# A change to a kernel

A Trainium2 kernel in raw Bass. Each change is traced through the code before it is run; then its result is given, and at the end why.

## The inputs

From the reference program:

~~~python
D_MODEL = 1024
BATCH = 1
SEQ = 256
DEPTH = 1
SB_HEADS = 8
SB_HEAD_DIM = 64
SB_WIDTH = SB_HEADS * SB_HEAD_DIM
SB_BLOCK = 128
POOL_WINDOWS = (2, 4, 8, 16)
POOL_GROUPS = 4
POOL_GROUP_DIM = 64
POOL_WIDTH = POOL_GROUPS * POOL_GROUP_DIM
GM_GROUPS = 4
GM_GROUP_DIM = 64
GM_WIDTH = GM_GROUPS * GM_GROUP_DIM
GM_CHUNK = 128
N_BRANCH = 3
D_FF = 4 * D_MODEL
RMS_EPS = 1e-6
IN_SIZES = (SB_WIDTH, SB_WIDTH, SB_WIDTH, POOL_WIDTH, GM_WIDTH, GM_WIDTH, N_BRANCH * D_MODEL)
D_IN = sum(IN_SIZES)
IN_SPLITS = tuple(int(s) for s in np.cumsum(IN_SIZES)[:-1])
DEPTH_2 = 2
N_MIXERS = 2
N_CONV_LAYERS = (DEPTH_2 + 1) // 2
N_ATTN_LAYERS = DEPTH_2 // 2
N_HEADS = 16
HEAD_DIM = D_MODEL // N_HEADS
MOBA_BLOCK = 256
MOBA_TOP_K = 3
Q_CHUNK = 64
CONV_WIDTH = 31
D_FF_2 = 4 * D_MODEL
N_MOD = 6
EPS = 1e-6
_drawn_inputs = setup_inputs
def setup_inputs(seed=0):
    out = dict(first_inputs(seed))
    for name, value in second_inputs(seed + 1).items():
        if name != "x":
            out[name + "_2"] = value
    return out
def setup_inputs(seed=0):
    import zlib
    import numpy as np
    out = dict(_drawn_inputs(seed))
    spreads = {}
    factors = {'gm_gain': 4.664,
     'b_spatial': 3.01,
     'mix_norm_g_2': 3.805,
     'conv_b_in_2': 8.0,
     'conv_dw_b_2': 8.0,
     'conv_ln_g_2': 4.692,
     'conv_ln_b_2': 8.0,
     'conv_b_out_2': 8.0,
     'attn_q_norm_g_2': 8.0,
     'attn_k_norm_g_2': 8.0}
    for name, (base, spread) in spreads.items():
        noise = np.random.default_rng([zlib.crc32(name.encode()), seed]).standard_normal(out[name].shape)
        drawn = base * np.exp(spread * noise) if base else spread * noise
        out[name] = __import__('jax').numpy.asarray(drawn.astype(out[name].dtype))
    for name, factor in factors.items():
        out[name] = (out[name] * factor).astype(out[name].dtype)
    return out
~~~

## The kernel

This version passes the check below. Parts that the changes do not touch are left out, as marked.

~~~python
from contextlib import ExitStack
import numpy as np
import concourse.bass as bass
from concourse import mybir
ALU = mybir.AluOpType
ACT = mybir.ActivationFunctionType
AX = mybir.AxisListType
F32 = mybir.dt.float32
F32R = mybir.dt.float32r
I32 = mybir.dt.int32
P = 128
SEQ = 256
TT = SEQ // P
D = 1024
KT = D // P
# ... lines 16 to 20 left out
SB_HEADS = 8
AT_HEADS = 16
TAPS = 31
PAD = TAPS - 1
SCALE = HD ** -0.5
NEG = -1e30
FAR = -3e37
WINDOWS = (2, 4, 8, 16)
U_Q, U_K, U_V, U_PU, U_GV, U_GATE = 0, 2, 4, 6, 8, 9
U_BR = 21
U_OUT = 25
U_MLP = (29, 73, 121)
U_CIN, U_COUT = 61, 69
U_QKV, U_WO = 105, 117
N_UNITS = 153
C_ID, C_ONE, C_TRI, C_M01, C_KEEP, C_NEG, C_DIST, C_SEL, C_END = 0, 128, 256, 384, 512, 640, 768, 1152, 1184
PARAMS = {}
_at = 0
for _name, _n in (("g_mix_pre", 8), ("g_ff_pre", 8), ("mix_g", 16), ("mlp_g", 16), ("conv_b_in", 16),
                  ("conv_dw_b", 8), ("conv_ln_g", 8), ("conv_ln_b", 8), ("pool_scale", 2), ("c", 8)):
    PARAMS[_name] = (_at, _n)
    _at += _n
N_MISC = _at
PARAMS["ada_b"] = (128, 96)
TAP_GROUPS = 8
CH = 32
STRIPS = P // CH
# ... lines 48 to 53 stand in the diff
    c = np.zeros((P, C_END), np.float32)
    i = np.arange(P)
    c[:, C_ID:C_ID + P] = np.eye(P)
    c[:, C_ONE:C_ONE + P] = 1.0
    c[:, C_TRI:C_TRI + P] = i[:, None] > i[None, :]
    c[:, C_M01:C_M01 + P] = i[:, None] < i[None, :]
    c[:, C_KEEP:C_KEEP + P] = i[:, None] <= i[None, :]
    c[:, C_NEG:C_NEG + P] = np.where(i[:, None] < i[None, :], 0.0, NEG)
    near = np.where(i[None, :] <= i[:, None], i[None, :] - i[:, None], FAR)
    c[:, C_DIST:C_DIST + P] = near
    c[:, C_DIST + P:C_DIST + 2 * P] = i[None, :] - i[:, None] - P
    c[:, C_DIST + 2 * P:C_SEL] = near
    c[:, C_SEL:] = i[:, None] % CH == np.arange(CH)[None, :]
    inv = np.zeros((P, 2, SEQ), np.float32)
    t = np.arange(SEQ) + 1.0
    for g, w in enumerate(WINDOWS):
        inv[HD * (g % 2):HD * (g % 2) + HD, g // 2] = 1.0 / np.minimum(t, float(w))
    return c, inv.reshape(P, 2 * SEQ)
def build_kernel(nc, x, w_in, w_pool, pool_scale, gm_gain, w_spatial, b_spatial, w_br_sb, w_br_pool,
                 w_br_gm, w_out, g_mix_pre, g_mix_post, g_ff_pre, g_ff_post, w_ff_in, w_ff_out,
                 c_2, ada_w_2, ada_b_2, mix_norm_g_2, mlp_norm_g_2, conv_w_in_2, conv_b_in_2,
                 conv_dw_2, conv_dw_b_2, conv_ln_g_2, conv_ln_b_2, conv_w_out_2, conv_b_out_2,
                 attn_w_qkv_2, attn_q_norm_g_2, attn_k_norm_g_2, attn_w_o_2, mlp_w1_2, mlp_w2_2,
                 consts, inv_count, out):
    ctx = ExitStack()
    with ctx:
        size = [(nc.sbuf_base + 63) // 64 * 64]
# ... lines 81 to 97 left out
        hTh = place("hTh", [P, KT, SEQ], F32R)
        hTl = place("hTl", [P, KT, SEQ], F32R)
        hid_area = area("hid", 16384)
        cst = place("cst", [P, C_END])
        pcol = place("pcol", [P, N_PCOL])
        modT = place("modT", [P, 96])
        cond = place("cond", [P, 16])
        stat = place("stat", [P, 352])
        zero_r = place("zero_r", [P, P], F32R)
        qk_gain = place("qk_gain", [P, 2])
        ada_area = area("ada", 16384)
        row_area = area("rows", 12288)
        acc_area = area("acc", 2048)
        big = area("big", 33600)
        assert size[0] <= nc.sbuf_usable_end
        hidh = hid_area("hidh", 0, [P, 8, SEQ], F32R)
        hidl = hid_area("hidl", 8192, [P, 8, SEQ], F32R)
        ada_raw = ada_area("ada_raw", 0, [P, 2, 4, 512])
        ada_acc = acc_area("ada_acc", 0, [P, 512])
        pool_mean = acc_area("pool_mean", 0, [P, 2, SEQ])
        row_a = row_area("row_a", 0, [P, D])
        row_b = row_area("row_b", 4096, [P, D])
        row_c = row_area("row_c", 8192, [P, D])
        junk_act = big("junk_act", 1024, [P, TT, 2, 512])
        junk_dve = big("junk_dve", 9216, [P, 512])
        row_s = big("row_s", 11264, [P, SEQ])
        y_tmp = big("y_tmp", 12288, [P, D])
        relu = big("relu", 16384, [P, 4 * SEQ])
        sqr = big("sqr", 20480, [P, 4 * SEQ])
# ... lines 127 to 133 stand in the diff
        kT = big("kT", 28672, [P, 4, SEQ])
        gv_sq = big("gv_sq", 16384, [P, SEQ])
        gm_row = big("gm_row", 20480, [P, SEQ])
        vS = ada_area("vS", 0, [P, TT, 512])
        sbt = ada_area("sbt", 4096, [P, 2, 3, 384])
        gt = ada_area("gt", 4096, [P, 3, 512])
        gv = ada_area("gv", 13312, [P, TT, SEQ])
        wpd = big("wpd", 21504, [P, 2, P])
        wsT = row_area("wsT", 0, [P, 4, P])
        pp = row_area("pp", 2048, [P, 2, 16 + SEQ])
        pa = row_area("pa", 4224, [P, 2, 16 + SEQ])
        pb = row_area("pb", 6400, [P, 2, 16 + SEQ])
        gu = row_area("gu", 8576, [P, 2, SEQ])
        bsp = row_area("bsp", 10624, [P, 2, P])
        inv = big("inv", 22528, [P, 2, SEQ])
        u_pad = big("u_pad", 0, [P, 2, 2, U_COLS])
        taps4 = big("taps4", 4608, [P, 3, 2, STRIPS, REP_COLS])
        cmean = big("cmean", 32064, [P, SEQ])
        cacc = hid_area("cacc", 0, [P, KT, SEQ])
        cxc = hid_area("cxc", 8192, [P, KT, SEQ])
        cvar = hid_area("cvar", 14336, [P, SEQ])
        ctmp = hid_area("ctmp", 15360, [P, SEQ])
        csg = row_area("csg", 4096, [P, 2, 2, SEQ])
        cshift = row_area("cshift", 4096, [P, SEQ])
        crstd = row_area("crstd", 5120, [P, SEQ])
        dw_sel = ada_area("dw_sel", 8192, [P, 2, TAP_GROUPS, STRIPS, CH])
        mid_acc = [hid_area("mid_acc0", 8192, [P, 512]), ada_acc]
        Qs = big("Qs", 0, [P, TT, D])
        Ks = big("Ks", 8192, [P, TT, D])
        Vs = big("Vs", 16384, [P, TT, D])
        aS = hid_area("aS", 0, [P, 4, 2, 384])
        aT = big("aT", 24576, [P, 2, 2, 384])
        qT2 = ada_area("qT2", 0, [P, KT, SEQ])
        kT2 = ada_area("kT2", 8192, [P, KT, SEQ])
        ps = ctx.enter_context(nc.psum_tensor("ps", [P, 8, 512], F32))
        ident = cst[:, C_ID:C_ID + P]
# ... lines 170 to 176 left out
        def par(name, j=0, n=1):
            at = PARAMS[name][0] + j
            return pcol[:, at:at + n]
# ... lines 180 to 205 left out
        dve_chain = sem("dve_chain")
# ... lines 207 to 259 left out
        glu_sig = sem("glu_sig")
        u_ok = sem("u_ok")
        dw_in = sem("dw_in")
# ... lines 263 to 265 left out
        sel_made = sem("sel_made")
        conv_pe = sem("conv_pe")
# ... lines 268 to 315 left out
        def load(sp, n, src, j=None):
# ... lines 317 to 323 left out
        def unit_w(pe, u, j, act_h, act_l, k0, bank, first, nk=4):
# ... lines 325 to 328 left out
            for k4 in range(0, nk, 4):
                for ct in range(UNIT // nk // P):
                    o = ps[:, bank + ct // 2, (ct % 2) * SEQ:(ct % 2 + 1) * SEQ]
                    c = slice(ct * P, (ct + 1) * P)
                    for k in range(k4, k4 + 4):
                        mm(pe, o, wh[:, k, c], act_h[:, k0 + k], first and k == 0 and ct % 2 == 0)
# ... lines 335 to 378 left out
        def unit_x(pe, u, j, act_h, act_l, k0, outs, first, nk=4, cols=512, final=False, need=None, tail=None):
# ... lines 380 to 392 left out
            if tail is not None:
                products(outs(0, 0), 0, slice(0, cols), first).then_inc(tile0_done, 1)
                products(outs(1, 0)[:, 0:SEQ], 1, slice(0, SEQ), first).then_inc(tile1_half, 1)
# ... lines 396 to 398 left out
            for tt in range(TT):
                for c in range(parts):
                    last = products(outs(tt, c), tt, slice(c * cols, (c + 1) * cols), first,
# ... lines 402 to 436 left out
        def x_transposes(pe, norm, ks, tt):
            for k in ks:
                o = tr_bank(k, NORM_BANKS[norm])[:, tt * P:(tt + 1) * P]
                last = nc.tensor.transpose(o, X[:, tt, k * P:(k + 1) * P], ident)
                if k % 2 and tt == TT - 1:
                    last.then_inc(tr_done, 1)
        def row_of_rstd(pe, norm):
            pe.wait_ge(rstd_ok, norm + 1)
            for tt in range(TT):
                last = nc.tensor.matmul(ps[:, ROW_BANK[norm], tt * P:(tt + 1) * P],
                                        rstd_col(0, tt).broadcast_to([P, P]), ident, start=True, stop=True)
# ... lines 448 to 476 left out
        def hT_act(act, norm, bias=None):
# ... lines 478 to 480 left out
            for k in range(KT):
                if norm == 0 and 1 <= k < KT - 1:
# ... lines 483 to 493 left out
        def hT_dve(dve, norm, b, scale, bias=None):
# ... lines 495 to 500 left out
            for kk in range(KT):
                k = kk + 1
                if k < KT:
# ... lines 504 to 506 left out
                dve.wait_ge(whole_made, 8 * norm + kk + 1)
                dve.wait_ge(hT_hi, 8 * b + kk + 1)
                if bias is None:
                    ins = nc.vector.tensor_tensor(hTl[:, kk], whole[:, kk], hTh[:, kk].bitcast(F32),
                                                  ALU.subtract)
                else:
                    ins = nc.vector.scalar_tensor_tensor(out=hTl[:, kk], in0=whole[:, kk], scalar=bias(kk),
                                                         in1=hTh[:, kk].bitcast(F32), op0=ALU.add,
                                                         op1=ALU.subtract)
                ins.then_inc(hT_lo, 1)
                if norm == 0 and k < KT:
                    first_lo_dve(dve, k)
        links = {"dve": 0, "act": 0, "pool": 0}
        def link(dve, ins):
            links["dve"] += 1
            ins.then_inc(dve_chain, 1)
            dve.wait_ge(dve_chain, links["dve"])
# ... lines 524 to 531 left out
        def rsqrt(dve, y, ss, v, a, n, ss2=None):
            if ss2 is None:
                link(dve, nc.vector.tensor_scalar(a, ss, 1.0 / n, EPS, ALU.mult, ALU.add))
            else:
                link(dve, nc.vector.scalar_tensor_tensor(out=a, in0=ss, scalar=EPS, in1=ss2, op0=ALU.add,
                                                         op1=ALU.add))
# ... lines 538 to 541 left out
            link(dve, nc.vector.tensor_scalar(y.bitcast(I32), y.bitcast(I32), -1.0, RSQRT_MAGIC,
                                              ALU.mult, ALU.add))
            for _ in range(3):
                link(dve, nc.vector.tensor_tensor(a, y, y, ALU.mult))
                link(dve, nc.vector.tensor_tensor(a, a, v, ALU.mult))
                link(dve, nc.vector.scalar_tensor_tensor(out=y, in0=a, scalar=1.5, in1=y, op0=ALU.add,
# ... lines 548 to 570 left out
        def first_sum_dve(dve, post, tt):
            nc.vector.tensor_scalar(first_col(post, tt), ss_col(post, 0, tt), EPS, None,
                                    ALU.add).then_inc(first_sums, 1)
# ... lines 574 to 576 left out
        def half_mean_dve(dve, root, post, tt):
            dve.wait_ge(first_sums, root + tt + 1)
            link(dve, nc.vector.tensor_scalar(half_col(post, tt), ss_col(post, 1, tt), first_col(post, tt), -0.5,
                                              ALU.add, ALU.mult))
        def newton_dve(dve, root, post, tt):
# ... lines 582 to 586 left out
            link(dve, nc.vector.scalar_tensor_tensor(out=y, in0=a, scalar=1.5, in1=y, op0=ALU.add, op1=ALU.mult))
# ... lines 588 to 629 left out
        def norm_dve(dve, norm, scale=None, between=lambda: None, scales=lambda: None):
# ... lines 631 to 641 left out
            else:
                dve.wait_ge(ss_act, SS_BEFORE[norm] + 4)
                dve.wait_ge(first_sums, root + 1)
                nc.vector.scalar_tensor_tensor(out=first_col(0, 1), in0=ss_col(0, 0, 1), scalar=EPS,
                                               in1=PART_SS, op0=ALU.add, op1=ALU.add).then_inc(first_sums, 1)
# ... lines 647 to 651 left out
            link(dve, nc.vector.tensor_tensor(v, ss_col(0, 1, 0, TT), first_col(0, 0, TT), ALU.add))
# ... lines 653 to 660 left out
            nc.vector.scalar_tensor_tensor(out=y, in0=a, scalar=1.5, in1=y, op0=ALU.add,
# ... lines 662 to 664 left out
        def stay_warm(n, bank=7, by=None):
            for _ in range(n):
                nc.tensor.matmul(ps[:, bank, 0:P], ident if by is None else by, ident if by is None else by,
                                 start=True, stop=True)
        def norm_pe(pe, norm, between=None):
            early, late = range(KT // 2), range(KT // 2, KT)
            if norm == 0:
                for tt in range(TT):
                    pe.wait_ge(x_in[tt], 16)
                    x_transposes(pe, norm, range(KT), tt)
# ... lines 675 to 724 left out
        def post_dve(dve, which, last, row):
# ... lines 726 to 729 left out
            def update(tt, c, done):
                x = halves(X, tt)[c]
                nc.vector.scalar_tensor_tensor(out=x, in0=y_half(tt, c), scalar=rstd_col(1, tt), in1=x,
                                               op0=ALU.mult, op1=ALU.add).then_inc(done, 1)
# ... lines 734 to 749 left out
        def gated_dve(dve, which, last, row, scale=None, base=0, between=lambda: None):
            for tt, c in QUARTERS[:3]:
# ... lines 752 to 754 left out
                nc.vector.tensor_tensor(x, x, y, ALU.add).then_inc((x_half, x_ver)[c], 1)
# ... lines 756 to 761 left out
            nc.vector.tensor_tensor(x, x, y, ALU.add).then_inc(x_part, 1)
# ... lines 763 to 766 left out
            nc.vector.tensor_tensor(x, x, y, ALU.add).then_inc(x_ver, 1)
# ... lines 768 to 778 left out
        def keep_row(dve, number, biases, row, half):
# ... lines 780 to 782 left out
            nc.vector.tensor_tensor(r, ps[:, 7], r, ALU.add).then_inc(ada_kept, 1)
# ... lines 784 to 789 left out
        def keep_four(dve):
            dve.wait_ge(ada_cols, FOUR + 1)
            nc.vector.tensor_tensor(modT[:, 0:16], ps[:, 7, 0:16], ada_bT[:, 0:16], ALU.add).then_inc(ada_kept, 1)
# ... lines 793 to 795 left out
        def mlp_pe(pe, m):
# ... lines 797 to 804 left out
            def first(u, j, kept):
# ... lines 806 to 816 left out
            def two_chunks(i, sums):
                n, s = 8 * i + (u0 + 2), u0 + 2
                first(n, s, 2 * i + (7 * m + 1))
# ... lines 820 to 822 left out
                first(n + 4, s + 4, 2 * i + (7 * m + 2))
# ... lines 824 to 834 left out
            first(n, n, 7 * m + 7)
# ... lines 836 to 909 left out
        def ada_half(dve, number, h, rows, acc):
            for k in range(4):
# ... lines 912 to 915 left out
                else:
                    dve.wait_ge(ada_step, step)
                    ins = nc.vector.scalar_tensor_tensor(out=acc, in0=w, scalar=s, in1=acc,
                                                         op0=ALU.mult, op1=ALU.add)
# ... lines 920 to 923 left out
        def ada_keep(dve, chunk, bank=6):
# ... lines 925 to 927 left out
            nc.vector.tensor_tensor(modT[:, at], ps[:, bank, 0:4], ada_bT[:, at], ALU.add).then_inc(ada_kept, 1)
# ... lines 929 to 976 left out
        def mlp_sp(sp, m, w1, w2, ada_free):
            u0 = U_MLP[m]
            v1, v2 = rows3(w1), rows3(w2)
            def first(n, j, c, h):
                load(sp, n, v1[:, 4 * h:4 * h + 4, bass.ds(c * 512, 512)], j)
            def second(n, j, c, h):
                load(sp, n, v2[:, bass.ds(c * 4, 4), h * 512:h * 512 + 512], j)
            for h in range(2):
                first(u0 + h, u0 + h, 0, h)
            sp.wait_ge(*ada_free)
            if m == 1:
                sp.wait_ge(ada_step, 8 + 8 * MID_PAST)
            for h in range(2):
                ada_load(sp, ADA_HEAD[m], h)
            for h in range(2):
                first(u0 + 2 + h, u0 + 2 + h, 1, h)
            for h in range(2):
                second(u0 + 4 + h, u0 + 4 + h, 0, h)
            def two_chunks(i):
                n, s = 8 * i + (u0 + 6), u0 + 6
                for j in range(8):
                    c = 2 * i + (2, 1, 3, 2)[j // 2]
                    (first, second)[j // 2 % 2](n + j, s + j, c, j % 2)
                    if m < 2 and j % 2 == 0:
                        ada_load(sp, ada_loop(m, i)[j // 4], j // 2 % 2)
            with nc.sync.Fori(0, 2, 1) as i:
                two_chunks(i)
            two_chunks(2)
            for h in range(2):
                second(u0 + 30 + h, u0 + 30 + h, 7, h)
                ada_load(sp, ADA_TAIL[m], h)
        ada_bT = par("ada_b", 0, 96)
        qsq = big("qsq", 24576, [P, TT, 512])
# ... lines 1010 to 1019 left out
        PAR_SRC = (("g_mix_pre", g_mix_pre), ("g_ff_pre", g_ff_pre), ("mix_g", mix_norm_g_2),
                   ("mlp_g", mlp_norm_g_2), ("conv_b_in", conv_b_in_2), ("conv_dw_b", conv_dw_b_2),
# ... lines 1022 to 1046 left out
        def parameters_in(eng, which, landed):
            for name, src in which:
                at, n = PARAMS[name]
# ... lines 1050 to 1057 left out
        def _(sp):
# ... lines 1059 to 1077 left out
            for c in range(4):
                for h in range(2):
                    if c == 0 and h == 0:
# ... lines 1081 to 1084 left out
                        continue
                    load(sp, 2 * c + h, win[:, 4 * h:4 * h + 4, 512 * c:512 * c + 512])
                    if 2 * c + h == 1:
                        sp.dma_start(cst[:, P:C_END], consts[:, P:C_END]).then_inc(cst_in, 16)
                    if 2 * c + h == 3:
                        parameter_loads()
                    elif 2 * c + h >= 5:
                        half = 2 * c + h - 5
                        ada_load(sp, ADA_IN[half // 2], half % 2)
            load(sp, U_GV, win[:, :, 2048:2304])
            for c in range(6):
                for h in range(2):
                    n = 2304 + 512 * c
                    load(sp, U_GATE + 2 * c + h, win[:, 4 * h:4 * h + 4, n:n + 512])
                    if c == 0 and h == 0:
                        ada_load(sp, ADA_IN[1], 1)
                    if c == 0 and h == 1:
                        misc_loads()
            load(sp, U_BR, rows3(w_br_pool[0]))
            load(sp, U_BR + 1, rows3(w_br_gm[0]))
            for c in range(2):
                load(sp, U_BR + 2 + c, rows3(w_br_sb[0])[:, :, 512 * c:512 * c + 512])
            def square(first, w):
                for c in range(2):
                    for h in range(2):
                        load(sp, first + 2 * c + h, rows3(w)[:, 4 * h:4 * h + 4, 512 * c:512 * c + 512])
            square(U_OUT, w_out[0])
            sp.wait_ge(z_done, SB_HEADS)
            for q in range(TAP_GROUPS):
                n = min(4, TAPS - 4 * q)
# ... lines 1115 to 1120 stand in the diff
                     rows3(conv_w_in_2[0])[:, :, D * h + SEQ * c:D * h + SEQ * c + SEQ])
            def cout(c, h):
                load(sp, U_COUT + 2 * h + c, rows3(conv_w_out_2[0])[:, 4 * h:4 * h + 4, 512 * c:512 * c + 512])
            def spread(c):
                sp.wait_ge(u_ok, 2 * c + 2)
                if c == 3:
                    sp.wait_ge(conv_pe, 2)
                for j in range(STRIPS):
                    for t in range(4):
                        sp.dma_start(taps4[CH * t:CH * t + CH, c % 3, :, j, :],
                                     u_pad[CH * j:CH * j + CH, c % 2, :, t:t + REP_COLS]).then_inc(
                                         taps_landed[c % 3], 16)
            for c in range(4):
                for h in range(2):
                    cin(c, h)
                    if c == 1:
                        ada_load(sp, ADA_LAST[0], h)
            spread(0)
            for c in range(2):
                cout(c, 0)
            spread(1)
            for c in range(2):
# ... lines 1143 to 1149 stand in the diff
                         rows3(attn_w_qkv_2[0])[:, 4 * h:4 * h + 4, 512 * c:512 * c + 512])
                    if c == 1:
                        ada_load(sp, ADA_LAST[1], h)
            for h in range(2):
                for c in range(2):
                    load(sp, U_WO + 2 * h + c, rows3(attn_w_o_2[0])[:, 4 * h:4 * h + 4, 512 * c:512 * c + 512])
            mlp_sp(sp, 2, mlp_w1_2[1], mlp_w2_2[1], (s_z, AT_HEADS))
            for tt in range(TT):
                sp.wait_ge(x_ver, 2 * 5 + tt + 1)
                sp.dma_start(out[0, tt * P:(tt + 1) * P, :], X[:, tt]).then_inc(out_sem, 16)
            sp.wait_ge(out_sem, 32)
        @block.tensor
        def _(pe):
            pe.wait_ge(zero_ok, 1)
            stay_warm(8, 2, zero_r[:].bitcast(F32))
            pe.wait_ge(ident_in, 16)
            def first_parameters():
                parameters_landed(pe)
                nc.tensor.transpose(ps[:, 0, 0:N_MISC], prow[0:N_MISC, 0],
                                    ident[0:N_MISC, 0:N_MISC]).then_inc(par_tr, 1)
            norm_pe(pe, 0, first_parameters)
            def other_parameters():
                pe.wait_ge(par_in[1], 16 * N_PAR_DMAS[1])
                nc.tensor.transpose(ps[:, 7, 0:96], prow[0:96, 1], ident[0:96, 0:96])
                for g in range(4):
                    last = nc.tensor.transpose(ps[:, 6, g * P:(g + 1) * P], wsrow[:, g], ident)
                last.then_inc(par_tr, 1)
            for c, bank in ((0, 0), (1, 2)):
                if c == 0:
# ... lines 1179 to 1182 left out
                    continue
# ... lines 1184 to 1262 left out
            def merged_transposes(c):
                pe.wait_ge(merged, 2 * c + 2)
                for tt in range(TT):
                    for k in range(4 * c, 4 * c + 4):
                        last = nc.tensor.transpose(tr_bank(k)[:, tt * P:(tt + 1) * P],
                                                   gate[:, c, tt, (k % 4) * P:(k % 4 + 1) * P], ident)
                        if tt and k % 2:
                            last.then_inc(tr_done, 1)
            pe.wait_ge(pool_gated, 1)
            branch_tile(pe, 0, 0)
            branch_tile(pe, 0, 1)
            pe.wait_ge(pool_gated, 2)
            branch_tile(pe, 1, 0)
            merged_transposes(0)
            branch_tile(pe, 1, 1)
            def square(first, b, between):
                for c in range(2):
                    if c:
                        between()
                    for h in range(2):
                        if c == 0:
                            unit_x_by_k(pe, first + h, 4 * h, lambda tt: y_bank(tt, 0), b,
                                        (lambda: None) if h else (lambda: merged_transposes(1)))
                            continue
                        unit_x(pe, first + 2 * c + h, None, hTh, hTl, 4 * h,
                               lambda tt, _, c=c: y_bank(tt, c), h == 0, final=h == 1)
            def square_by_rows(first, b):
                for h in range(2):
                    for c in range(2):
                        unit_x(pe, first + 2 * h + c, None, hTh, hTl, 4 * h,
# ... lines 1293 to 1301 stand in the diff
            norm_pe(pe, 1)
            mlp_pe(pe, 0)
            def conv_in(c):
                if c >= 2:
                    pe.wait_ge(u_ok, 2 * (c - 1))
                units = [U_CIN + 2 * c + h for h in range(2)]
                if c == 0:
                    unit_w_by_k(pe, units, 0, [cin_bank(c), cin_bank(c) + 1], 3, nk=8)
                    return
                for h in range(2):
                    unit_w(pe, units[h], None, hTh, hTl, 0, cin_bank(c) + h, True, nk=8)
# ... lines 1313 to 1323 stand in the diff
                    pe.wait_ge(cs_xc, k + 1)
                    mm(pe, ps[:, 4, 0:SEQ], ones, cacc[:, k], k == 0)
                for k in (2 * c, 2 * c + 1):
                    pe.wait_ge(cs_sq, k + 1)
                    last = mm(pe, ps[:, 4, SEQ:2 * SEQ], ones, cxc[:, k])
                return last
            norm_pe(pe, 2)
            conv_in(0)
            conv_in(1)
            conv_in(2)
            ada_sum(pe, ADA_MID[0][0], mid_acc[0], 7)
            conv(0)
            conv_in(3)
            pe.wait_ge(conv_kept, 2)
            for k in range(2):
                last = mm(pe, ps[:, 4, 0:SEQ], ones, cacc[:, k], k == 0)
            last.then_inc(first_sum, 1)
            conv(1)
            pe.wait_ge(first_mean, 1)
            moments(0)
            conv(2)
            moments(1)
            pe.wait_ge(ada_kept, event(ADA_MID[0][0]) + 2)
            conv(3)
            moments(2)
            moments(3).then_inc(cs_sum, 1)
            ada_sum(pe, ADA_MID[1][0], mid_acc[1], 7)
# ... lines 1351 to 1355 left out
            def qkv(c, between=lambda: None):
                if 2 <= c < 4:
                    pe.wait_ge(qk_kept, c - 1)
                for h in range(2):
                    if c == 0:
                        unit_x_by_k(pe, U_QKV + h, 4 * h, lambda tt: ps[:, tt], 6)
                        continue
# ... lines 1363 to 1366 left out
            def unit_tile(u, tt, k0, o, first, need=None):
# ... lines 1368 to 1371 left out
                for k in range(4):
                    if need is not None:
                        pe.wait_ge(hT_lo, need + k0 + k + 1)
                    mm(pe, o, hTh[:, k0 + k, t], wh[:, k], first and k == 0)
# ... lines 1376 to 1379 left out
            def qk_transposes(src, which):
                pe.wait_ge(qk_n, which + 1)
                for f in range(4):
                    for k in (2 * f, 2 * f + 1):
                        for tt in range(TT):
                            at = (k % 2) * SEQ + tt * P
                            last = nc.tensor.transpose(ps[:, QK_BANK[which][f], at:at + P],
                                                       src[:, tt, k * P:(k + 1) * P], ident)
# ... lines 1388 to 1414 left out
            def pair_transposes(k):
# ... lines 1416 to 1418 left out
                for i in range(2):
                    for q in range(3):
                        c = slice(q * P, (q + 1) * P)
                        last = nc.tensor.transpose(ps[:, 2 + i, c], aS[:, k % 4, i, c], ident)
# ... lines 1423 to 1460 left out
        def _(act):
# ... lines 1462 to 1467 left out
            nc.scalar.activation(cond[:, 8:16], par("c", 0, 8), ACT.Sigmoid).then_inc(cond_sig, 1)
# ... lines 1469 to 1505 left out
            for s in range(12):
                if s == 10:
                    act.wait_ge(mix_done, 1)
                    for k in range(2):
                        nc.scalar.activation(hidh[:, 4 + k], ps[:, 5, k * SEQ:(k + 1) * SEQ], ACT.Copy,
                                             scale=par("pool_scale", k)).then_inc(o_hi, 1)
# ... lines 1512 to 1551 left out
            for c in range(4):
                act_step(act, U_CIN + 2 * c)
                act.wait_ge(used, U_CIN + 2 * c + 2)
                for i in range(2):
                    if c >= 2:
                        act.wait_ge(u_ok, 2 * (c - 2) + i + 1)
                    nc.scalar.activation(csg[:, c % 2, i], ps[:, cin_bank(c) + 1, i * SEQ:(i + 1) * SEQ],
                                         ACT.Sigmoid, bias=par("conv_b_in", 8 + 2 * c + i)).then_inc(glu_sig, 1)
                act_step(act, U_CIN + 2 * c + 1)
                if c == 2:
                    act.wait_ge(conv_pe, 2)
                    for k in range(2):
                        nc.scalar.activation(cacc[:, k], ps[:, 4, k * SEQ:(k + 1) * SEQ], ACT.Identity,
                                             bias=par("conv_dw_b", k)).then_inc(conv_kept, 1)
# ... lines 1566 to 1568 left out
            for k in range(KT):
                act.wait_ge(cs_xc, k + 1)
                nc.scalar.activation(cxc[:, k], cacc[:, k], ACT.Square).then_inc(cs_sq, 1)
# ... lines 1572 to 1579 left out
            for k in range(KT + 1):
                if k < KT:
                    act.wait_ge(cs_ln, k + 1)
                    nc.scalar.activation(cxc[:, k], cxc[:, k], ACT.Silu,
                                         bias=par("conv_ln_b", k)).then_inc(cs_y, 1)
# ... lines 1585 to 1651 left out
        def _(dve):
# ... lines 1653 to 1659 left out
            first_scaled(dve, 0, lambda k: par("g_mix_pre", k))
            hT_dve(dve, 0, 0, lambda k: par("g_mix_pre", k))
# ... lines 1662 to 1664 left out
            link(dve, nc.vector.tensor_tensor(cond[:, 0:8], cond[:, 8:16], par("c", 0, 8), ALU.mult))
# ... lines 1666 to 1699 left out
            def log_not(h):
# ... lines 1701 to 1713 left out
                link(dve, nc.vector.scalar_tensor_tensor(out=t3, in0=z, scalar=SCALE, in1=t2,
                                                         op0=ALU.mult, op1=ALU.add))
                link(dve, nc.vector.tensor_tensor(diagonals(t3), diagonals(t3), n2, ALU.add))
            for s in range(12):
                dve_step(dve, U_GATE + s)
                if 1 <= s < SB_HEADS + 1:
# ... lines 1720 to 1722 left out
                    nc.vector.tensor_tensor(t3, t3, ps[:, 6, 0:384], ALU.add).then_inc(arg_done, 1)
# ... lines 1724 to 1732 left out
                if s == 9:
                    dve.wait_ge(mix_done, 2)
                    for i in range(2):
                        o = gt[:, 0, i * SEQ:(i + 1) * SEQ].rearrange("p (t n) -> p t n", t=TT)
                        m = ps[:, 6, i * SEQ:(i + 1) * SEQ].rearrange("p (t n) -> p t n", t=TT)
                        link(dve, nc.vector.tensor_tensor(o, m, bsp[:, i:i + 1].broadcast_to([P, TT, P]),
                                                          ALU.add))
                    nc.vector.tensor_tensor(gt[:, 0], gt[:, 0], gu[:].rearrange("p k n -> p (k n)"),
                                            ALU.mult).then_inc(o_val, 1)
                    for k in range(2):
                        dve.wait_ge(o_hi, 6)
                        nc.vector.scalar_tensor_tensor(out=hidl[:, 4 + k], in0=ps[:, 5, k * SEQ:(k + 1) * SEQ],
                                                       scalar=par("pool_scale", k), in1=hidh[:, 4 + k].bitcast(F32),
# ... lines 1746 to 1757 left out
            for c in range(2):
                for tt in range(TT):
                    dve.wait_ge(*((br_tile, 2 * c + tt + 1) if 2 * c + tt < 3 else (used, U_BR + 2)))
                    g, sum_ = gate[:, 4 + c, tt], gate[:, 2 + c, tt]
                    link(dve, nc.vector.tensor_tensor(g, g, ps[:, 2 * c + tt], ALU.mult))
                    dve.wait_ge(pool_gated, c + 1)
                    nc.vector.tensor_tensor(sum_, sum_, g, ALU.add).then_inc(two_merged, 1)
            dve_step(dve, U_BR)
            def last_branch(c, tt):
                dve.wait_ge(*((sb_tile, c + 1) if tt == 0 else (used, U_BR + 3 + c)))
                dve.wait_ge(gate_sig, 2 + c + 1)
                g = gate[:, c, tt]
                link(dve, nc.vector.tensor_tensor(g, g, ps[:, 4 + 2 * c + tt], ALU.mult))
                dve.wait_ge(two_merged, 2 * c + tt + 1)
                nc.vector.tensor_tensor(g, g, gate[:, 2 + c, tt], ALU.add).then_inc(merged, 1)
            last_branch(0, 0)
            last_branch(0, 1)
            dve_step(dve, U_BR + 1)
            last_branch(1, 0)
            merged_dve(dve, 1, 0)
            last_branch(1, 1)
            dve_step(dve, U_BR + 2)
            merged_dve(dve, 1, 1)
            dve_step(dve, U_BR + 3)
            for h in range(2):
                ada_unit(dve, ADA_HEAD[0][0], h)
# ... lines 1784 to 1789 stand in the diff
            dve.wait_ge(row_a_in, 16)
            post_dve(dve, 0, U_OUT + 3, row_a)
            norm_dve(dve, 1, lambda k: par("g_ff_pre", k), lambda: ada_keep(dve, ADA_HEAD[0], 7))
            hT_dve(dve, 1, 2, lambda k: par("g_ff_pre", k))
            late_steps(dve, U_OUT + 3)
            mlp_dve(dve, 0)
            dve.wait_ge(row_b_in, 16)
            def mod_scales(layer, vec):
                sc = (layer * 6 + vec + 1) * 8
                g = par("mix_g" if vec == 0 else "mlp_g", 8 * layer, 8)
                link(dve, nc.vector.scalar_tensor_tensor(out=modT[:, sc:sc + 8], in0=modT[:, sc:sc + 8],
                                                         scalar=1.0, in1=g, op0=ALU.add, op1=ALU.mult))
                dve_inc(mod_ok)
            def mod_hT(norm, b, layer, vec, last):
                hT_dve(dve, norm, b, lambda k: mod_scale(layer, vec, k), lambda k: mod_shift(layer, vec, k))
                late_steps(dve, last)
            def first_scales():
                keep_four(dve)
                mod_scales(0, 0)
            post_dve(dve, 1, U_MLP[0] + 31, row_b)
            norm_dve(dve, 2, lambda k: mod_scale(0, 0, k), scales=first_scales)
            mod_hT(2, 3, 0, 0, U_MLP[0] + 31)
            dve.wait_ge(tr_done, 16)
            link(dve, nc.vector.memset(u_pad[:, :, :, 0:PAD], 0.0))
            link(dve, nc.vector.memset(u_pad[:, :, :, PAD + SEQ:], 0.0))
            def glu(c):
                if c >= 2:
                    dve.wait_ge(*taps_in(c - 2))
                for i in range(2):
                    dve.wait_ge(glu_sig, 2 * c + i + 1)
                    nc.vector.scalar_tensor_tensor(
                        out=u_pad[:, c % 2, i, PAD:PAD + SEQ],
# ... lines 1822 to 1841 stand in the diff
                        op1=ALU.subtract).then_inc(cs_xc, 1)
                if k == 1:
                    mid_unit(dve, 1, 1)
            dve.wait_ge(cs_sum, 1)
            nc.vector.tensor_scalar(cvar[:], ps[:, 4, SEQ:2 * SEQ], 1.0 / D, EPS, ALU.mult,
                                    ALU.add).then_inc(var_ok, 1)
            dve.wait_ge(var_ok, 1)
            dve.wait_ge(shift_ok, 1)
            nc.vector.tensor_tensor(cvar[:], cvar[:], ctmp[:], ALU.subtract).then_inc(var_ok, 1)
            dve.wait_ge(shift_ok, 2)
            for k in range(2):
                nc.vector.tensor_tensor(cacc[:, k], cacc[:, k], cshift[:], ALU.subtract).then_inc(cs_xc, 1)
            dve.wait_ge(var_ok, 2)
            dve.wait_ge(ln_guess, 1)
            link(dve, nc.vector.tensor_tensor(ctmp[:], crstd[:], crstd[:], ALU.mult))
            link(dve, nc.vector.scalar_tensor_tensor(out=ctmp[:], in0=ctmp[:], scalar=-0.5, in1=cvar[:],
                                                     op0=ALU.mult, op1=ALU.mult))
            link(dve, nc.vector.scalar_tensor_tensor(out=crstd[:], in0=ctmp[:], scalar=1.5, in1=crstd[:],
                                                     op0=ALU.add, op1=ALU.mult))
            for k in range(KT + 2):
                if k < KT:
                    if k + 2 < KT:
                        nc.vector.tensor_tensor(cacc[:, k + 2], cacc[:, k + 2], cshift[:],
                                                ALU.subtract).then_inc(cs_xc, 1)
                    dve.wait_ge(cs_xc, KT + k + 1)
                    nc.vector.scalar_tensor_tensor(out=cxc[:, k], in0=cacc[:, k],
                                                   scalar=par("conv_ln_g", k), in1=crstd[:],
# ... lines 1869 to 1886 left out
            for c in range(4):
# ... lines 1888 to 1890 left out
                nc.vector.tensor_reduce(stat[:, 64 + 16 * c:80 + 16 * c].rearrange("p (t h) -> p t h", t=TT),
                                        qsq[:].rearrange("p t (h d) -> p t h d", d=HD), AX.X,
                                        ALU.add).then_inc(qk_ss, 1)
# ... lines 1894 to 1913 left out
            def pair_arguments(s):
                if s >= 4:
                    dve.wait_ge(s_tr, s - 3)
                for i in range(2):
                    dve.wait_ge(s_z, 2 * s + i + 1)
                    slope = float(np.float32(2.0 ** (-8.0 * (2 * s + i + 1) / AT_HEADS))) / SCALE
                    nc.vector.scalar_tensor_tensor(out=aS[:, s % 4, i], in0=dist, scalar=slope,
                                                   in1=ps[:, 5 + 2 * i, 0:384],
                                                   op0=ALU.mult, op1=ALU.add).then_inc(s_arg, 1)
# ... lines 1923 to 1953 left out
        def _(pool):
            nc.gpsimd.memset(zero_r[:].bitcast(F32), 0.0).then_inc(zero_ok, 1)
            parameters_in(pool, PAR_SRC[5:], par_in_pool)
            nc.gpsimd.memset(pp[:, :, 0:16], 0.0)
            link_pool(pool, nc.gpsimd.memset(wpd[:], 0.0))
            nc.gpsimd.sem_inc(pad_ok, 1)
            pool.wait_ge(p_kept, 1)
            pool.wait_ge(misc_in, 16 * N_MISC_DMAS)
            pool.wait_ge(ada_kept, 2 + 1)
            src = pp
            for g, w in enumerate(WINDOWS):
                dst, at = (pa, pb)[g % 2], w - 1
                link_pool(pool, nc.gpsimd.tensor_tensor(dst[:, :, at:], src[:, :, at:],
                                                        src[:, :, at - w // 2:16 + SEQ - w // 2], ALU.add))
                r = slice(HD * (g % 2), HD * (g % 2) + HD)
                link_pool(pool, nc.gpsimd.tensor_tensor(pool_mean[r, g // 2], dst[r, g // 2, 16:],
                                                        inv[r, g // 2], ALU.mult))
                src = dst
            nc.gpsimd.tensor_tensor(pp[:, :, 16:], pool_mean[:], pp[:, :, 16:],
                                    ALU.subtract).then_inc(pool_in, 1)
            pool.wait_ge(o_lo, 8)
            pool.dma_start(row_a[:], row(g_mix_post[0])).then_inc(row_a_in, 16)
            pool.dma_start(row_b[:], row(g_ff_post[0])).then_inc(row_b_in, 16)
            pool.dma_start(row_c[:], row(conv_b_out_2[0])).then_inc(row_c_in, 16)
            pool.wait_ge(x_ver, 2)
            bias_row(pool, 0, row_a, 0, 2)
            mlp_pool(pool, 0)
            pool.wait_ge(dw_ok, 1)
            mid_load(pool, 0, 0)
# ... lines 1983 to 1993 stand in the diff
            mid_load(pool, 1, 0)
# ... lines 1995 to 2002 stand in the diff
            link_pool(pool, nc.gpsimd.tensor_tensor(row_c[:], row_c[:], row_a[:], ALU.mult))
            for tt in range(TT):
                link_pool(pool, nc.gpsimd.tensor_tensor(X[:, tt], X[:, tt], row_c[:], ALU.add))
            nc.gpsimd.sem_inc(pool_x, 1)
            pool.wait_ge(cs_ln, KT)
            bias_row(pool, 1, row_b, 0, 5)
            pool.wait_ge(x_ver, 6)
            bias_row(pool, 2, row_a, 1, 2)
            mlp_pool(pool, 1)
            pool.wait_ge(x_ver, 8)
            bias_row(pool, 3, row_b, 1, 5)
            for k in range(PAIRS):
                pool.wait_ge(s_recip, k + 1)
                for j, c in enumerate(query_tiles):
                    a = aS[:, k % 4, :, c]
                    y = s_col(k, 12 + 2 * j, 2).unsqueeze(2).broadcast_to([P, 2, c.stop - c.start])
                    nc.gpsimd.tensor_tensor(a, a, y, ALU.mult).then_inc(s_p, 1)
            mlp_pool(pool, 2)
_INS = ["x", "w_in", "w_pool", "pool_scale", "gm_gain", "w_spatial", "b_spatial", "w_br_sb", "w_br_pool",
        "w_br_gm", "w_out", "g_mix_pre", "g_mix_post", "g_ff_pre", "g_ff_post", "w_ff_in", "w_ff_out",
        "c_2", "ada_w_2", "ada_b_2", "mix_norm_g_2", "mlp_norm_g_2", "conv_w_in_2", "conv_b_in_2",
        "conv_dw_2", "conv_dw_b_2", "conv_ln_g_2", "conv_ln_b_2", "conv_w_out_2", "conv_b_out_2",
        "attn_w_qkv_2", "attn_q_norm_g_2", "attn_k_norm_g_2", "attn_w_o_2", "mlp_w1_2", "mlp_w2_2"]
def kernel(**inputs):
    import concourse.bacc as bacc
    from concourse.bass_utils import run_bass_kernel_spmd
# ... lines 2029 to 2041 left out
~~~

## The check

Each version is built for the chip and then run in the instruction-level simulator with its race detector on. The run must end, and the outputs must be finite and agree with the reference within bounds. A version can fail by a data race, a semaphore race, a deadlock, NaN or inf, wrong values, a read of memory that it has not written, or a refusal by the build. The simulator fills memory that was never written with NaN and refuses most reads of bytes that still belong to an earlier tile. The race detector takes semaphore waits and drains, with what follows from them, as order. Queue order serves between TensorE's matmuls and transposes, except in the row-tile case below; on another engine it does not order a compute instruction's write after an earlier compute instruction's read, whatever the distance. It also counts as data races, when nothing orders them, two engines on one PSUM bank and 32-partition quadrant, reads included; two matmuls from different row tiles of one tiling mode into one bank and quadrant; and two Pool instructions in which different Q7 cores both read or both write the same 16 partitions, the cores being counted from each operand's start partition. A wait on an engine's compute instruction covers its earlier compute instructions. Most reads of SBUF or PSUM bytes last written under another tensor's name are refused, padding included.

## Change 1, to the kernel above

~~~diff
--- before.py
+++ after.py
@@ -48,6 +48,9 @@
 N_CH = D // CH
 PARAMS["conv_dw"] = (256, TAP_GROUPS * N_CH)
 N_PCOL = 256 + TAP_GROUPS * N_CH
+PARAMS["vector_dw"] = (224, TAPS)
+K_VECTOR = 4
+K_TENSOR = (0, 1, 2, 3, 5, 6, 7)
 U_COLS = PAD + SEQ + 2
 REP_COLS = 4 * (TAP_GROUPS - 1) + SEQ
 def shape_constants():
@@ -127,7 +130,7 @@
         whole = big("whole", 24576, [P, KT, SEQ])
         ada_four = big("ada_four", 24576, [P, 4 * 512])
         prow = big("prow", 16384, [P, 2, P])
-        dwrow = big("dwrow", 24576, [P, 2, P])
+        dwrow = big("dwrow", 24576, [P, 3, P])
         wsrow = big("wsrow", 18432, [P, 4, P])
         gate = big("gate", 0, [P, 6, TT, 512])
         qT = big("qT", 24576, [P, 4, SEQ])
@@ -1115,6 +1118,7 @@
                 r = CH * (q % 4)
                 sp.dma_start(dwrow[r:r + CH, q // 4, 0:CH * n].rearrange("g (s c) -> g s c", c=CH),
                              conv_dw_2[0, 4 * q:4 * q + n].rearrange("s (g c) -> g s c", c=CH)).then_inc(dw_in, 16)
+            sp.dma_start(dwrow[0:TAPS, 2], conv_dw_2[0, :, P * K_VECTOR:P * K_VECTOR + P]).then_inc(dw_in, 16)
             mlp_sp(sp, 0, w_ff_in[0], w_ff_out[0], (o_lo, 8))
             def cin(c, h):
                 load(sp, U_CIN + 2 * c + h,
@@ -1143,7 +1147,7 @@
                 cout(c, 1)
             spread(2)
             spread(3)
-            mlp_sp(sp, 1, mlp_w1_2[0], mlp_w2_2[0], (conv_pe, KT))
+            mlp_sp(sp, 1, mlp_w1_2[0], mlp_w2_2[0], (conv_pe, len(K_TENSOR)))
             for c in range(6):
                 for h in range(2):
                     load(sp, U_QKV + 2 * c + h,
@@ -1293,9 +1297,10 @@
                                lambda tt, _, c=c: y_bank(tt, c), h == 0, need=8 * b if c == 0 else None,
                                tail=TAIL_BANK[2] if c == 1 and h == 1 else None)
             def conv_taps():
-                pe.wait_ge(dw_in, 16 * TAP_GROUPS)
+                pe.wait_ge(dw_in, 16 * TAP_GROUPS + 16)
                 for g in range(2):
-                    last = nc.tensor.transpose(ps[:, 6, g * P:(g + 1) * P], dwrow[:, g], ident)
+                    nc.tensor.transpose(ps[:, 6, g * P:(g + 1) * P], dwrow[:, g], ident)
+                last = nc.tensor.transpose(ps[:, 6, 2 * P:2 * P + TAPS], dwrow[0:TAPS, 2], ident[0:TAPS, 0:TAPS])
                 last.then_inc(dw_tr, 1)
             square(U_OUT, 1, conv_taps)
             pe.wait_ge(dw_ok, 1)
@@ -1313,11 +1318,14 @@
             def conv(c):
                 pe.wait_ge(*taps_in(c))
                 for kk in range(2):
-                    pe.wait_ge(sel_made, 2 * c + kk + 1)
+                    if 2 * c + kk == K_VECTOR:
+                        continue
+                    n = K_TENSOR.index(2 * c + kk)
+                    pe.wait_ge(sel_made, n + 1)
                     for q in range(TAP_GROUPS):
                         for j in range(STRIPS):
                             last = mm(pe, ps[CH * j:CH * j + CH, 4 + c, kk * SEQ:(kk + 1) * SEQ],
-                                      dw_sel[:, kk, q, j], taps4[:, c % 3, kk, j, 4 * q:4 * q + SEQ], q == 0)
+                                      dw_sel[:, n % 2, q, j], taps4[:, c % 3, kk, j, 4 * q:4 * q + SEQ], q == 0)
                     last.then_inc(conv_pe, 1)
             def moments(c):
                 for k in (2 * c, 2 * c + 1):
@@ -1784,6 +1792,7 @@
                 dve_step(dve, U_OUT + h)
             dve.wait_ge(dw_tr, 1)
             at, n = PARAMS["conv_dw"]
+            nc.vector.tensor_copy(par("vector_dw", 0, TAPS), ps[:, 6, n:n + TAPS])
             link(dve, nc.vector.tensor_copy(pcol[:, at:at + n], ps[:, 6, 0:n]))
             no_tap = CH * (TAPS % 4)
             nc.vector.memset(pcol[no_tap:P, at + n - N_CH:at + n], 0.0).then_inc(dw_ok, 1)
@@ -1822,20 +1831,35 @@
                         in0=ps[:, cin_bank(c), i * SEQ:(i + 1) * SEQ],
                         scalar=par("conv_b_in", 2 * c + i), in1=csg[:, c % 2, i], op0=ALU.add,
                         op1=ALU.mult).then_inc(u_ok, 1)
+            def vector_taps(first, past):
+                k = K_VECTOR
+                for s in range(first, past):
+                    x, ws = u_pad[:, k // 2 % 2, k % 2, s:s + SEQ], par("vector_dw", s)
+                    if s == 0:
+                        link(dve, nc.vector.tensor_scalar(cacc[:, k], x, ws, par("conv_dw_b", k), ALU.mult, ALU.add))
+                    else:
+                        link(dve, nc.vector.scalar_tensor_tensor(out=cacc[:, k], in0=x, scalar=ws, in1=cacc[:, k],
+                                                                 op0=ALU.mult, op1=ALU.add))
             for c in range(CHUNKS):
                 dve_step(dve, U_CIN + 2 * c)
+                if c == 3:
+                    vector_taps(16, 20)
                 glu(c)
+                if c == 2:
+                    vector_taps(0, 6)
                 dve_step(dve, U_CIN + 2 * c + 1)
                 if c < 3:
                     mid_unit(dve, c // 2, c % 2)
                 if c == 2:
                     ada_keep(dve, ADA_MID[0], 7)
+                    vector_taps(6, 16)
+            vector_taps(20, TAPS)
             dve.wait_ge(first_mean, 1)
             for k in range(KT):
-                if k < 2:
+                if k < 2 or k == K_VECTOR:
                     nc.vector.tensor_tensor(cacc[:, k], cacc[:, k], cmean[:], ALU.subtract).then_inc(cs_xc, 1)
                 else:
-                    dve.wait_ge(conv_pe, 2 * (k // 2) + 2)
+                    dve.wait_ge(conv_pe, sum(n // 2 <= k // 2 for n in K_TENSOR))
                     nc.vector.scalar_tensor_tensor(
                         out=cacc[:, k], in0=ps[:, 4 + k // 2, (k % 2) * SEQ:(k % 2 + 1) * SEQ],
                         scalar=par("conv_dw_b", k), in1=cmean[:], op0=ALU.add,
@@ -1983,11 +2007,12 @@
             pool.wait_ge(ada_step, STEPS_BEFORE_MID)
             dw = par("conv_dw", 0, TAP_GROUPS * N_CH).rearrange("p (q g) -> p q g", q=TAP_GROUPS)
             s4 = sel.unsqueeze(1).unsqueeze(1).broadcast_to([P, TAP_GROUPS, STRIPS, CH])
-            def stationaries(k):
-                if k >= 2:
-                    pool.wait_ge(conv_pe, k - 1)
+            def stationaries(n):
+                k = K_TENSOR[n]
+                if n >= 2:
+                    pool.wait_ge(conv_pe, n - 1)
                 w = dw[:, :, STRIPS * k:STRIPS * (k + 1)].unsqueeze(3).broadcast_to([P, TAP_GROUPS, STRIPS, CH])
-                nc.gpsimd.tensor_tensor(dw_sel[:, k % 2], s4, w, ALU.mult).then_inc(sel_made, 1)
+                nc.gpsimd.tensor_tensor(dw_sel[:, n % 2], s4, w, ALU.mult).then_inc(sel_made, 1)
             mid_load(pool, 0, 1)
             stationaries(0)
             stationaries(1)
@@ -1995,8 +2020,8 @@
             stationaries(2)
             stationaries(3)
             mid_load(pool, 1, 1)
-            for k in range(4, KT):
-                stationaries(k)
+            for n in range(4, len(K_TENSOR)):
+                stationaries(n)
             pool.wait_ge(ada_kept, event(8) + 2)
             pool.wait_ge(row_c_in, 16)
             pool.wait_ge(tr_done, 16)
~~~

### Trace

1. The diff, hunk by hunk.
- Constants: `PARAMS["vector_dw"] = (224, TAPS)`, `K_VECTOR = 4`, `K_TENSOR` of seven channel tiles.
- `dwrow` grows from [P,2,P] to [P,3,P] at big+24576.
- SP: a ninth DMA into `dwrow[0:TAPS, 2]`, incrementing `dw_in`.
- `mlp_sp(1)` waits for `conv_pe` 7 instead of 8.
- `conv_taps`: waits for 16 more on `dw_in`, with a third transpose into bank 6, columns 256:287.
- `conv(c)`: skips tile 4 and indexes `sel_made` and `dw_sel` by n.
- DVE: a copy into `vector_dw`.
- DVE: `vector_taps`, in pieces (0,6), (6,16), (16,20), (20,31), writing `cacc[:, 4]` from `u_pad[:, 0, 0]`; the subtract loop's branches and `conv_pe` counts also change.
- Pool: `stationaries(n)` by position in `K_TENSOR`.

2. Does `vector_dw` overlap other columns? `ada_b` is 128 to 223, `vector_dw` is 224 to 254, and `conv_dw` starts at 256. `N_MISC` is 8+8+16+16+16+8+8+8+2+8 = 98. The columns are free.

3. `dwrow` now covers 24576 to 26112; the added 512 bytes lie where `qT` (24576 to 28672) and `whole` tile 1 also lie. The SP queue has `sp.wait_ge(z_done, SB_HEADS)` before these DMAs, and the old pieces of `dwrow` already lay over `qT` tile 0. The new piece covers half of tile 1, a tile that the same head count covers. The next write of `whole` tile 1 is in `hT_dve(dve, 1, ...)`, after `dve.wait_ge(dw_tr, 1)`, which follows the last transpose. Both sides are ordered.

4. The new transpose reads `dwrow[0:31, 2]`, and the DMA writes exactly rows 0:31 and 128 columns. The full count is 16*8+16 = 144 from nine DMAs, so `dw_in` at 144 means all have landed. Its output is [128, 31] at `ps[:, 6, 256:287]`, inside the 512-column bank. The DVE copy reads `n:n + TAPS` with n = 8*32 = 256, after `dw_tr`. Increment and read agree.

5. The new `tensor_copy` into `vector_dw` has no increment. The following copy goes through `link`, which waits on a later DVE instruction, and a wait covers the engine's earlier ones. The weights are settled long before the taps.

6. Conv counts. `conv(0)` gives `conv_pe` 1, 2; `conv(1)` 3, 4; `conv(2)` only n = 4 (k = 5), giving 5; `conv(3)` 6, 7. The subtract waits are: k=2,3: 4; k=5: the members 0,1,2,3,5, so 5; k=6,7: 7. `mlp_sp` waits for 7. Every target is reachable and means the tile it names.

7. Stationaries: n=2 waits for `conv_pe` 1 and refills slot 0, used by n=0; n=4 waits for 3 (n=2 done); n=6 waits for 5 (n=4 done). PE waits for `sel_made` n+1 and reads slot n % 2. For k=5, n=4, slot 0 on both sides. The reuse holds.

8. Does a cycle arise? `vector_taps` waits only on its own `dve_chain`. Pool's last stationaries need `conv_pe` up to 5, and those convs need `taps_in`, which needs `u_ok` from `glu`. No tap waits directly for a conv. `glu(3)` waits for `taps_in(1)`, which needs `u_ok` 4 only. No cycle is seen in the printed lines.

9. Is the source of the taps kept? For k=4, `u_pad[:, k // 2 % 2, k % 2]` is slot 0, half 0, written by `glu(2)`. `glu(3)` writes slot 1. The values survive through s=30. Columns s:s+256 reach at most 286; column 30 is the first data column and 0:30 are the zeroed pad. Tap 30 reads 30:286, the data itself, as a causal filter needs. Values are right.

10. Is the first tap ordered after the write it reads? For c=2, `glu(2)` issues i=0, writing `u_pad[:, 0, 0, 30:286]` with `.then_inc(u_ok, 1)` (u_ok 5), then i=1 (u_ok 6). The diff then has directly
`if c == 2: vector_taps(0, 6)`.
At s=0 the DVE issues `tensor_scalar(cacc[:, 4], u_pad[:, 0, 0, 0:256], ...)`. Columns 30:256 overlap the i=0 write. `link` places its wait after this `tensor_scalar`, so it cannot order the read.

11. Could a wait in between supply the order? The only one is `dve.wait_ge(glu_sig, 6)` before i=1. That increment is ACT's sigmoid, which for c=2, i=1 waits for `u_ok` 2*(0)+1+1 = 2, far below 5. PE's `conv_in(2)` waits for `u_ok` 2. Neither chain contains the i=0 write. No `u_ok` wait on DVE follows the write and precedes the tap.

12. Does the one instruction between them (i=1) suffice? The Trainium skill's VectorE page says the DRAIN does not make a same-engine read-after-write safe, and that AWS's compiler also wants a semaphore there. It does report that one intervening DVE op removed the stale read on silicon. The check, however, takes waits and drains as order. The kernel's own style agrees: `hT_dve` waits on `whole_made` with the next tile's write already issued between, and the layer norm loop waits on `cs_xc` with later subtracts between. So the i=0 write and the s=0 read stay unordered.

13. Remaining taps: from s=1 on, each follows a `link`, whose wait covers both glu instructions. `vector_taps(16, 20)` comes after earlier links. The last tap is linked before the in-place subtract of `cmean`. `cacc[:, 4]` is bytes 4096 to 5120 of the hid area, clear of `mid_acc0` at 8192 and `cxc` at 8192; `hidh` in those bytes was used by the MLP finished before norm 2. These are fine.

14. Operand rules: two pointer scalars in the s=0 op are both F32 in SBUF, and all operands start at partition 0. Legal.

15. Weighing: one fault stands, the unordered read of `u_pad[:, 0, 0]` by the first tap right after `glu(2)`. It is in straight-line code and present on every schedule. Values, counts and space otherwise agree. The forecast is a data race; the doubt is whether the intervening half counts as order.

Verdict before the run: it fails with a data race (chance of passing: 14 in 100).

### Result

The version failed with a data race.

~~~text
RaceCondition: Single-core race (core 0)
READ(u_pad_98) without proper synchronization with prior op WRITE(u_pad_98) which is DVE instruction #413, but this READ is only synchronized with DVE instructions through #410.
Prior Instruction I-8624 : DVE TensorScalarPtr wait:S[glu_sig]>=5 out=[dt.float32@u_pad_98_set+30:[[1152, 128], [1, 256]]] in=[dt.float32@ps_set+1024:[[4096, 128], [1, 256]], dt.float32@pcol_56_set+52:[[512, 128], [1, 1]], dt.float32@csg_105_set:[[1024, 128], [1, 256]]] op0=AluOpType.add reverse0=False op1=AluOpType.mult reverse1=False apply_transpose=False is_tensor_scalar_addr=False is_scalar_tensor_tensor=True is_tensor_tensor_scan=False negate_second_output=False  update:S[u_ok]++1
Current Instruction I-8627 : DVE TensorScalarPtr out=[dt.float32@cacc_101_set+1024:[[2048, 128], [1, 256]]] in=[dt.float32@u_pad_98_set:[[1152, 128], [1, 256]], dt.float32@pcol_56_set+224:[[512, 128], [1, 1]], dt.float32@pcol_56_set+68:[[512, 128], [1, 1]]] op0=AluOpType.mult reverse0=False op1=AluOpType.add reverse1=False apply_transpose=False is_tensor_scalar_addr=False is_scalar_tensor_tensor=False is_tensor_tensor_scan=False negate_second_output=False  update:S[dve_chain]++1
~~~

## Trying a fix

Step 10 found this fault, and step 12 held: I-8624, DVE instruction #413, writes `u_pad` with `u_ok` 5, and I-8627, the first tap, reads it while synchronized only through #410. `u_ok` 6 after `glu(2)` covers both halves, so DVE must wait for it before `vector_taps(0, 6)`.

~~~diff
--- before.py
+++ after.py
@@ -1847,4 +1847,5 @@
                 glu(c)
                 if c == 2:
+                    dve.wait_ge(u_ok, 2 * c + 2)
                     vector_taps(0, 6)
                 dve_step(dve, U_CIN + 2 * c + 1)
~~~

The wait for `u_ok` 6 ends after both writes of `glu(2)`, which stand before it in DVE's own stream, so it needs nothing new and cannot deadlock. Increments 7 and 8 come from `glu(3)`, after the wait, so the count is exact. What remains is a fault that this one hid: the early write of `cacc[:, 4]` against older users of the hid area, or a left-out line that still counts eight tensor tiles. Chance of passing: 86 in 100.

The patched version passed the check.

The run confirms that the wait closes the race and hides no second fault in the simulator; the patched version was not run on a chip. The patch cures the fault. The try's "so DVE must wait for it" is too strong: the first tap reads only half 0, so `u_ok` 5 suffices. Waiting for 6 also orders the first tap after the i=1 half, which that tap does not read. All 31 taps of channel tile 4 stay on the Vector engine.

## Why change 1 failed

The rule, from the message and the check's text: a DVE read after a DVE write needs a wait or drain; queue order does not serve. Before the change no printed DVE line read `u_pad`; its reader was the DMA in `spread(c)`, behind `sp.wait_ge(u_ok, 2 * c + 2)`.

For the chip, the VectorE page says the DRAIN does not make a same-engine read-after-write safe, but also that one intervening DVE op removed the stale reads measured. Here the i=1 half intervenes, so harm to this pair is unclear; not run on a chip.

The trace in hindsight. The forecast was right. Step 10 decided it, with step 11 excluding the `glu_sig` wait and step 12 the intervening half. Step 8 agrees with the printed lines: `glu(3)` waits for `taps_in(1)`, and `spread(1)` waits for `u_ok` 4, so the number holds. The result settles the doubt that step 15 left: one intervening DVE instruction is not order for the detector. Step 8 rested partly on left-out lines (`taps_in`, `load`); the patched version bears out its no-deadlock finding in the simulator.

To carry over. When new work on the Vector engine reads a buffer that the same engine has just written, look for a wait or a drain that covers the write before the first read; a helper that waits after its own instruction leaves that first read uncovered.
